# A change to a kernel

A Trainium2 kernel in Tile for eight cores. Each change is traced through the code before it is run; then its result is given, and at the end why.

## The inputs

From the reference program:

~~~python
D_MODEL = 1024
BATCH = 1
SEQ = 2048
DEPTH = 2
CHUNK = 64
N_META = 16
EPS = 1e-6
N_EVEN = (DEPTH + 1) // 2
N_ODD = DEPTH // 2
CONV_W = 4
LRU_WIDTH = D_MODEL
LRU_BLOCKS = 4
LRU_BLOCK = LRU_WIDTH // LRU_BLOCKS
RG_LRU_C = 8.0
SSD_WIDTH = D_MODEL
SSD_HEAD_DIM = 64
SSD_HEADS = SSD_WIDTH // SSD_HEAD_DIM
SSD_GROUPS = 2
SSD_HPG = SSD_HEADS // SSD_GROUPS
SSD_STATE = 128
SSD_CHUNK = CHUNK
SSD_CONV_DIM = SSD_WIDTH + 2 * SSD_GROUPS * SSD_STATE
EVEN_SPLITS = (LRU_WIDTH, 2 * LRU_WIDTH, 2 * LRU_WIDTH + SSD_WIDTH,
               2 * LRU_WIDTH + SSD_WIDTH + SSD_CONV_DIM)
EVEN_IN = 2 * LRU_WIDTH + SSD_WIDTH + SSD_CONV_DIM + SSD_HEADS
EVEN_MIX = LRU_WIDTH + SSD_WIDTH
SB_HEADS = 16
SB_HEAD_DIM = D_MODEL // SB_HEADS
SB_WIDTH = SB_HEADS * SB_HEAD_DIM
SB_BLOCK = 128
ODD_IN = 4 * SB_WIDTH
kernel_name = 'hybrid_rglru_ssd_stickbreaking_meta'
~~~

The reference program's inputs, by name, type and shape, before any split over the cores:

~~~text
x: bfloat16 [1, 2048, 1024]
meta: bfloat16 [16, 1024]
even_norm: bfloat16 [1, 1024]
even_w_in: bfloat16 [1, 1024, 4624]
lru_conv_w: bfloat16 [1, 4, 1024]
lru_conv_b: bfloat16 [1, 1024]
lru_w_a: bfloat16 [1, 4, 256, 256]
lru_b_a: bfloat16 [1, 1024]
lru_w_x: bfloat16 [1, 4, 256, 256]
lru_b_x: bfloat16 [1, 1024]
lru_lambda: bfloat16 [1, 1024]
ssd_conv_w: bfloat16 [1, 4, 1536]
ssd_conv_b: bfloat16 [1, 1536]
ssd_dt_bias: bfloat16 [1, 16]
ssd_a_log: bfloat16 [1, 16]
ssd_d: bfloat16 [1, 16]
ssd_norm: bfloat16 [1, 1024]
even_w_out: bfloat16 [1, 2048, 1024]
odd_norm: bfloat16 [1, 1024]
odd_w_in: bfloat16 [1, 1024, 4096]
odd_w_out: bfloat16 [1, 1024, 1024]
final_norm: bfloat16 [1024]
~~~

## The kernel

This version passes the check below. Parts that the changes do not touch are left out, as marked.

~~~python
from concourse import mybir
import concourse.bass as bass
from concourse.libnrt import ArmIdentity
from concourse.kernels.custom_comms.operand import get_peer_info
BF = mybir.dt.bfloat16
F32 = mybir.dt.float32
AF = mybir.ActivationFunctionType
ALU = mybir.AluOpType
GROUP = [list(range(8))]
L = 272
TT = [(0, 128), (128, 128), (256, 16)]
NWARM = 16
# ... lines 13 to 18 left out
def arm_route(arm):
    me = arm.logical % 8
    base = arm.logical - me
    if me:
        return me, (CORE[base], get_peer_info(arm.pa, CORE[base]).peer_dma_mask)
    return 0, sum(bin(get_peer_info(CORE[base + r], arm.pa).peer_dma_mask).count("1") for r in range(1, 8))
def bc(ap, shape):
    return ap.to_broadcast(shape)
def kernel(tc, ins, outs):
    nc = tc.nc
    out = outs[0]
    V, S, G, T = nc.vector, nc.scalar, nc.gpsimd, nc.tensor
    from contextlib import ExitStack
    with ExitStack() as es:
# ... lines 33 to 40 stand in the diff
        pid_v = nc.vector.partition_id()
        def psj():
            return pj.tile([128, 512], F32, name="psj")
        def psx():
            return px.tile([128, 512], F32, name="psx")
        def pst():
            return pt.tile([128, 1024], BF, name="pst")
        x = ins["x"][0]
        ET = mybir.EngineType
        xt = [keep_p.tile([128, 1024], BF, name=f"xt{i}") for i in range(3)]
        fnb = cp.tile([128, 1024], BF, name="fnb")
        metat = fnb[0:16, :]
        w1 = ins["even_w_in"][0].rearrange("(k p) n -> p k n", p=128)
        wdt = cp.tile([128, 8, 16], BF, name="wdt")
        rowsA = cp.tile([80, 128], BF, name="rowsA")
        rowsB = cp.tile([68, 128], BF, name="rowsB")
        hrow = cp.tile([1, 48], BF, name="hrow")
        wga = cp.tile([128, 8, 256], BF, name="wga")
        wgx = cp.tile([128, 8, 256], BF, name="wgx")
# ... lines 60 to 76 left out
        rl(nc.sync, rowsA[32:40, :], ins["lru_conv_b"][0])
        wc1 = {}
        for c in (8, 6, 7, 0, 1):
            wc1[c] = wchunk(w1[:, :, c * 512:c * 512 + 512])
        nc.sync.dma_start(out=wga[:], in_=ins["lru_w_a"][0].rearrange("b (k p) j -> p (b k) j", p=128))
        nc.sync.dma_start(out=wgx[:], in_=ins["lru_w_x"][0].rearrange("b (k p) j -> p (b k) j", p=128))
        for c in (4, 5, 2, 3):
            wc1[c] = wchunk(w1[:, :, c * 512:c * 512 + 512])
        def w1col(c, k):
            return wc1[c // 4][:, k, (c % 4) * 128:(c % 4) * 128 + 128]
        ident = cp.tile([128, 128], BF, name="ident")
        identf = cp.tile([128, 128], F32, name="identf")
        onesf = cp.tile([128, 128], F32, name="onesf")
        trif = cp.tile([128, 128], F32, name="trif")
# ... lines 91 to 96 stand in the diff
        selb = cp.tile([96, 16, 128], BF, name="selb")
        epst = cp.tile([128, 1], F32, name="epst")
        pws = cp.tile([128, 8], F32, name="pws")
        ftab = cp.tile([128, 8], F32, name="ftab")
        flag = cp.tile([128, 1], F32, name="flag")
        nflag = cp.tile([128, 1], F32, name="nflag")
        LCW, LCB, BA, BX, LAM, SN, ON, SCW, SCB, EN = 0, 32, 40, 48, 56, 64, 72, 80, 128, 140
        prm = cp.tile([128, 160], F32, name="prm")
        def col(b, i):
            return prm[:, b + i:b + i + 1]
        hb = cp.tile([128, 16], F32, name="hb")
        c2 = cp.tile([128, 8], F32, name="c2")
        c2n = cp.tile([128, 8], F32, name="c2n")
        tmp8 = cp.tile([128, 8], F32, name="tmp8")
        hb48 = cp.tile([128, 48], F32, name="hb48")
        nega = cp.tile([128, 16], F32, name="nega")
        dcol = cp.tile([128, 8], F32, name="dcol")
        h1 = keep_p.tile([128, 8, L], BF, name="h1")
# ... lines 115 to 117 left out
        with tc.sbuf_pool(name="l1", bufs=1) as l1, tc.sbuf_pool(name="l1r", bufs=2) as l1r, tc.sbuf_pool(name="l1d", bufs=3) as l1d, tc.manual_schedule(engines={ET.Activation, ET.PE, ET.DVE, ET.Pool}):
# ... lines 119 to 125 left out
            V.memset(selb[:], 0.0)
            V.memset(onesf[:], 1.0)
            V.memset(epst[:], EPS)
            V.memset(onesb[:], 1.0)
# ... lines 130 to 134 left out
            S.activation(tmp8[:, 0:1], epst[:], AF.Exp)
            wsrc = selb[:, 0:4, :].rearrange("p h c -> p (h c)")
            def warm(n):
                w = pst()[:].bitcast(F32)
                for _ in range(n):
                    T.matmul(w, selb[:, 0, :], wsrc, start=True, stop=True)
            warm(NWARM)
            G.affine_select(out=identf[:], in_=onesf[:], pattern=[[-1, 128]], compare_op=ALU.is_equal, fill=0.0, base=0, channel_multiplier=1)
# ... lines 143 to 148 left out
            for q in range(3):
                G.affine_select(out=sel[:], in_=sel[:], pattern=[[-1, 16]], compare_op=ALU.not_equal, fill=1.0, base=-32 * q, channel_multiplier=1)
            V.tensor_copy(flag[:], ftab[:, bass.ds(pid_v, 1)])
            V.tensor_copy(ident[:], identf[:])
            V.tensor_scalar(nflag[:], flag[:], -1.0, 1.0, ALU.mult, ALU.add)
            for i in range(2):
                S.activation(mtf[:, i * 1024:i * 1024 + 1024], xt[i][:, :], AF.Square, scale=1.0 / 32, accum_out=ss[:, i:i + 1])
            V.tensor_scalar(xt[2][0:16, :], xt[2][0:16, :], nflag[0:16, :], None, ALU.mult)
            V.tensor_scalar(metat, metat, flag[0:16, :], None, ALU.mult)
            V.tensor_tensor(xt[2][0:16, :], xt[2][0:16, :], metat, ALU.add)
            S.activation(mtf[0:16, 2048:3072], xt[2][0:16, :], AF.Square, scale=1.0 / 32, accum_out=ss[0:16, 2:3])
            V.tensor_scalar(ss[:, 0:2], ss[:, 0:2], EPS, None, ALU.add)
            G.tensor_tensor(ss[:, 0:2], ss[:, 0:2], pws[:, 0:2], ALU.pow)
            for i in range(2):
                V.tensor_scalar(us[i], xt[i][:], ss[:, i:i + 1], None, ALU.mult)
            V.tensor_scalar(ss[0:16, 2:3], ss[0:16, 2:3], EPS, None, ALU.add)
            G.tensor_tensor(ss[0:16, 2:3], ss[0:16, 2:3], pws[0:16, 0:1], ALU.pow)
            V.tensor_scalar(us[2][0:16, :], xt[2][0:16, :], ss[0:16, 2:3], None, ALU.mult)
            ps = pst()
            T.transpose(ps[:, 0:68], rowsB[:], ident[0:68, 0:68])
            warm(11)
            V.tensor_copy(prm[:, 80:148], ps[:, 0:68])
            G.affine_select(out=trif[:], in_=onesf[:], pattern=[[1, 128]], compare_op=ALU.is_ge, fill=0.0, base=0, channel_multiplier=-1)
            def dg(t):
                diag = l1d.tile([128, 4, 128], BF, name="diag")
                w = prm[:, LCW + t:LCW + t + 25:8] if t < 8 else prm[:, SCW + t - 8:SCW + t - 8 + 37:12]
                G.tensor_tensor(diag[:], ident[:].unsqueeze(1).to_broadcast([128, 4, 128]), w.unsqueeze(2).to_broadcast([128, 4, 128]), ALU.mult)
                return diag
            order = (8, 9, 10, 11, 0, 1, 2, 3, 4, 5, 6, 7)
            sdiag = [dg(8 + order[0]), dg(8 + order[1])]
            for k in range(8):
                if k % 2:
                    ps = psx()[:].bitcast(BF)
                else:
                    ps = pst()[:]
                for i, (o, n) in enumerate(XT):
                    T.transpose(ps[:, o:o + n], us[i][0:n, k * 128:k * 128 + 128], ident[0:n, 0:n])
# ... lines 186 to 207 left out
            def dt_a():
                ps = psx()
                for i, (o, n) in enumerate(TT):
                    for k in range(8):
                        T.matmul(ps[0:n, i * 16:i * 16 + 16], uT[:, k, o:o + n], wdt[:, k, :], start=(k == 0), stop=(k == 7))
                for i, (o, n) in enumerate(TT):
                    V.tensor_tensor(dt[0:n, i, :], ps[0:n, i * 16:i * 16 + 16], hb48[0:n, 0:16], ALU.add)
                V.tensor_scalar(tmp8[:], prm[:, LAM:LAM + 8], -1.0, None, ALU.mult)
                S.activation(dt[:], dt[:], AF.Softplus)
                S.activation(tmp8[:], tmp8[:], AF.Softplus)
# ... lines 218 to 222 left out
            def dt_b():
                ps = psx()
                T.matmul(ps[:, 0:16], trif[:], adt[:, 0, :], start=True, stop=True)
                T.matmul(ps[:, 16:32], onesf[:], adt[:, 0, :], start=True, stop=False)
                T.matmul(ps[:, 16:32], trif[:], adt[:, 1, :], start=False, stop=True)
                T.matmul(ps[0:16, 32:48], onesf[:, 0:16], adt[:, 0, :], start=True, stop=False)
                T.matmul(ps[0:16, 32:48], onesf[:, 0:16], adt[:, 1, :], start=False, stop=False)
                T.matmul(ps[0:16, 32:48], trif[0:16, 0:16], adt[0:16, 2, :], start=False, stop=True)
                T.matmul(ps[:, 48:64], onesf[:], adt[:, 0, :], start=True, stop=False)
                T.matmul(ps[:, 48:64], onesf[:], adt[:, 1, :], start=False, stop=False)
                T.matmul(ps[:, 48:64], onesf[0:16, :], adt[0:16, 2, :], start=False, stop=True)
                return ps
            def dt_b2(ps):
# ... lines 236 to 238 left out
                V.tensor_tensor(dend[:], cum[:, 3:4, :].to_broadcast([128, 3, 16]), cum[:, 0:3, :], ALU.subtract)
                S.activation(dend[:], dend[:], AF.Exp)
                S.activation(etot[:], cum[:, 3, :], AF.Exp)
                V.tensor_scalar(ncum[:], cum[:, 0:3, :], -1.0, None, ALU.mult)
                V.memset(cs[:], 0.0)
            def dt_c():
                ps = psx()
                for i, (o, n) in enumerate(TT):
                    T.transpose(ps[0:16, o:o + n], cum[0:n, i, :], identf[0:n, 0:n])
                return ps
            def dt_c2(ps):
                V.tensor_copy(cT0[:], ps[0:16, 0:L])
                V.tensor_copy(cs[0:16, 0:L], cT0[:])
                V.tensor_tensor(cT[:], cT0[:], cs[0:16, 0:L], ALU.subtract)
                V.tensor_copy(cm[:], cT[:])
                V.tensor_copy(cs[32:48, 0:L], cm[:])
                V.tensor_tensor(cT[:], cT[:], cm[:], ALU.subtract)
# ... lines 256 to 260 left out
            def decay_c():
                ps = psx()
                T.matmul(ps[0:16, 0:256], onesb[0:96, 0:16], csC[:].rearrange("p h t -> p (h t)"), start=True, stop=True)
                V.tensor_tensor(dC[:], ps[0:16, 0:256].rearrange("p (h t) -> p h t", h=16), ncum[0:16, 2, :].unsqueeze(2).to_broadcast([16, 16, 16]), ALU.add)
                V.tensor_scalar(dC[:], dC[:], 0.0, None, ALU.min)
                S.activation(dC[:], dC[:], AF.Exp)
                S.activation(ecT[:], cT0[:], AF.Exp)
            def decay(h):
                ps = psx()
                T.matmul(ps[:, 0:416], selb[:, h, :], cs[:], start=True, stop=False)
                T.matmul(ps[:, 0:416], ident[:], mask[:], start=False, stop=True)
                S.activation(MT[:, h, 0:272], ps[:, 0:272], AF.Exp, bias=ncum[:, 0, h:h + 1])
                S.activation(MT[:, h, 272:416], ps[:, 272:416], AF.Exp, bias=ncum[:, 1, h:h + 1])
            EB = l1.tile([128, 8, L], BF, name="EB")
            def ebro(j):
                ps = psx()
                T.matmul(ps[:, 0:L], selh[:, j, :], ecT[:], start=True, stop=True)
                S.copy(EB[:, j, :], ps[:, 0:L])
# ... lines 279 to 287 left out
            def conv(diag, raw):
                q = psj()
                T.matmul(q[:, 0:L], diag[:, 3, :], raw[:], start=True, stop=False)
                for k in (2, 1, 0):
                    d = 3 - k
                    T.matmul(q[:, d:L], diag[:, k, :], raw[:, 0:L - d], start=False, stop=(k == 0))
# ... lines 294 to 299 left out
            SS = l1.tile([128, 8, 132], BF, name="SS")
            SR = l1.tile([128, 8, 132], BF, name="SR")
            gm = l1.tile([128, 2, 416], BF, name="gm")
            gmC = l1.tile([16, 2, 16], BF, name="gmC")
            def sconv(t, diag, raw, act):
                q = conv(diag, raw)
                if act:
                    S.activation(xbc[:, t, :], q[:, 0:L], AF.Silu, bias=col(SCB, t))
                else:
                    V.tensor_scalar(xbc[:, t, :], q[:, 0:L], col(SCB, t), None, ALU.add)
            def lconv(t, diag, raw):
                q = conv(diag, raw)
                V.tensor_scalar(lx[:, t, :], q[:, 0:L], col(LCB, t), None, ALU.add)
            def gmat(g):
# ... lines 314 to 318 left out
                S.copy(gm[:, g, :], ps[:, 0:416])
                V.tensor_tensor(gmC[:, g, :], ps[0:16, 416:432], trif[0:16, 0:16], ALU.mult)
            def xtok(t):
                ps = pst()
                for i, (o, n) in enumerate(TT):
                    T.transpose(ps[0:n, i * 128:i * 128 + 128], xbc[:, t, o:o + n], ident[:])
                if t >= 8:
                    S.copy(Bt[:, 0:2, (t - 8) * 128:(t - 8) * 128 + 128], ps[:, 0:256].rearrange("p (i c) -> p i c", i=2))
                    S.copy(Bt[0:16, 2, (t - 8) * 128:(t - 8) * 128 + 128], ps[0:16, 256:384])
# ... lines 328 to 402 left out
            with tc.collective(replica_groups=GROUP, shared_outs=[SR[:]], sems=1) as cc:
                inc = cc.remote_dma_broadcast_einops(SR[:], SS[:], remote_sem=cc.sems[0], rearrange="R p S f -> S p R f")
                cc.wait_inc(cc.sems[0], inc, acquire=[SR[:]])
# ... lines 406 to 419 left out
            def gates(t):
# ... lines 421 to 428 left out
                S.activation(tr[:, t, :], p[:, 0:L], AF.Tanh, scale=0.5, bias=hb[:, t:t + 1], accum_out=lsum[:, t:t + 1])
                S.activation(bb[:, t, :], p2[:, 0:L], AF.Tanh, scale=0.5, bias=hb[:, 8 + t:9 + t])
                S.activation(aa[:, t, :], tr[:, t, :], AF.Exp, scale=c2[:, t:t + 1], bias=c2[:, t:t + 1])
                S.activation(th[:, t, :], tr[:, t, :], AF.Tanh, scale=c2n[:, t:t + 1], bias=c2n[:, t:t + 1])
            def gates2(t):
                sq = l1r.tile([128, L], F32, name="sq")
                G.tensor_tensor(sq[:], aa[:, t, :], aa[:, t, :], ALU.mult)
                V.scalar_tensor_tensor(bb[:, t, :], bb[:, t, :], 1.0, lx[:, t, :], ALU.add, ALU.mult)
                V.scalar_tensor_tensor(th[:, t, :], sq[:], 1.0, th[:, t, :], ALU.add, ALU.mult)
            ch = l1.tile([128, 8, 128], F32, name="ch")
            CO = Xe[:, 1].rearrange("p h q -> p (h q)").rearrange("p (j c) -> p j c", j=8)
            SI = l1.tile([128, 8, 128], BF, name="SI")
            et = l1.tile([128, 8, 2], F32, name="et")
            diagD = Xe[:, 0].rearrange("p h q -> p (h q)").rearrange("p (j c) -> p j c", j=8)
            def chain(r):
                if r == 0:
                    V.memset(ch[:, 0, :], 0.0)
                    G.memset(CO[:, 0, :], 0.0)
                    V.tensor_tensor(et[:], SR[:, :, 128:130], SR[:, :, 130:132], ALU.add)
                for a in range(2):
                    V.scalar_tensor_tensor(ch[:, r + 1, a * 64:a * 64 + 64], ch[:, r, a * 64:a * 64 + 64],
                                           et[:, r, a:a + 1], SR[:, r, a * 64:a * 64 + 64], ALU.mult, ALU.add)
                G.tensor_copy(CO[:, r + 1, :], ch[:, r + 1, :])
            def chain_end():
                with tc.collective(replica_groups=GROUP, shared_outs=[SI[:]], sems=1) as cc:
                    inc = cc.remote_dma_broadcast_einops(SI[:], CO, remote_sem=cc.sems[0], rearrange="R p S f -> S p R f")
                    cc.wait_inc(cc.sems[0], inc, acquire=[SI[:]])
# ... lines 456 to 458 left out
            lconv(*lp.pop(0))
# ... lines 460 to 464 left out
            for t in range(2, 8):
                if t + 1 < 8:
                    lp.append((t + 1, ldiag[t + 1], evac(proj(t + 1))))
                    if t + 2 < 8:
                        ldiag.append(dg(t + 2))
                lconv(*lp.pop(0))
# ... lines 471 to 487 left out
            LS = l1.tile([128, 16], F32, name="LS")
            LR = l1.tile([128, 8, 16], F32, name="LR")
            lv = LS[:].rearrange("p (a t) -> p a t", a=2)
            V.tensor_reduce(lpre[:], tr[:, :, 0:16], mybir.AxisListType.X, ALU.add)
            V.scalar_tensor_tensor(lsum[:], lsum[:], 256.0, lpre[:], ALU.add, ALU.subtract)
            V.tensor_tensor(lsum[:], lsum[:], c2[:], ALU.mult)
            S.activation(lv[:, 0, :], lsum[:], AF.Exp)
            for t in range(6, 8):
                gates2(t)
            G.tensor_tensor(diagD, ident[:].unsqueeze(1).to_broadcast([128, 8, 128]), dcol[:].unsqueeze(2).to_broadcast([128, 8, 128]), ALU.mult)
            G.tensor_tensor(Xd[:, 0:2], Xd[:, 0:2], dt[:, 0:2, :].unsqueeze(3).to_broadcast([128, 2, 16, 64]), ALU.mult)
            G.tensor_tensor(Xd[0:16, 2], Xd[0:16, 2], dt[0:16, 2, :].unsqueeze(2).to_broadcast([16, 16, 64]), ALU.mult)
# ... lines 500 to 505 left out
            for t in range(8):
                V.scalar_tensor_tensor(bb[:, t, :], th[:, t, :], 0.5, bb[:, t, :], ALU.mult, ALU.mult)
                V.tensor_tensor_scan(hl[:, t, 0:16], aa[:, t, 0:16], bb[:, t, 0:16], 0.0, ALU.mult, ALU.add)
                V.tensor_scalar(ini[:, t:t + 1], hl[:, t, 15:16], flag[:], None, ALU.mult)
                V.tensor_tensor_scan(hl[:, t, 16:272], aa[:, t, 16:272], bb[:, t, 16:272], ini[:, t:t + 1], ALU.mult, ALU.add)
            V.tensor_copy(lv[:, 1, :], hl[:, :, 271])
            with tc.collective(replica_groups=GROUP, shared_outs=[LR[:]], sems=1) as cc:
                inc = cc.remote_dma_broadcast_einops(LR[:], LS[:], remote_sem=cc.sems[0], repeat="R p f -> S p R f")
                cc.wait_inc(cc.sems[0], inc, acquire=[LR[:]])
            for t in range(8):
                p = proj(16 + t)
                S.activation(zs[:, t, :], p[:, 0:L], AF.Silu)
# ... lines 518 to 521 left out
            def ssq(acc, sq2, first, last):
                if first:
                    acc.append(pst()[:].bitcast(F32))
                    T.matmul(acc[-1][:, 0:8], mask[0:1, 0:128], onesb[0:1, 0:8], start=True, stop=False)
                for i, (o, n) in enumerate(TT):
                    T.matmul(acc[-1][0:n, i:i + 1], sq2[:, o:o + n], onesb[:, 0:1], start=False, stop=False)
                if last:
                    T.matmul(acc[-1][:, 0:8], mask[0:1, 0:128], onesb[0:1, 0:8], start=False, stop=True)
            def rstd_a(pcols, inv):
                rs = l1r.tile([128, 3], F32, name="rs")
                rh = l1r.tile([128, 2, 3], BF, name="rh")
                V.tensor_scalar(rs[:], pcols, inv, EPS, ALU.mult, ALU.add)
                G.tensor_tensor(rs[:], rs[:], pws[:, 0:3], ALU.pow)
                V.tensor_copy(rh[:, 0, :], rs[:])
                V.tensor_tensor(rh[:, 1, :], rs[:], rh[:, 0, :], ALU.subtract)
                return rh
            def rstd_b(rh):
                pb = psx()
                for i, (o, n) in enumerate(TT):
                    for q in range(2):
                        T.matmul(pb[:, o:o + n], rh[0:n, q, i:i + 1].to_broadcast([n, 128]), ident[0:n, 0:n], start=(q == 0), stop=(q == 1))
                return pb
            rbs = l1.tile([128, 2, L], F32, name="rbs")
            def ynorm(g, rh):
                rb = rstd_b(rh)
                S.copy(rbs[:, g, :], rb[:, 0:L])
# ... lines 548 to 552 left out
            def carries():
# ... lines 554 to 558 left out
                V.tensor_tensor_scan(fl(chh), fl(ca), fl(cb), 0.0, ALU.mult, ALU.add)
                V.tensor_tensor(ini[:], ini[:], chh[:, :, bass.ds(pid_v, 1)].rearrange("p t o -> p (t o)"), ALU.add)
            def lscan(j):
                V.tensor_tensor_scan(hl[:, j, 16:272], aa[:, j, 16:272], bb[:, j, 16:272], ini[:, j:j + 1], ALU.mult, ALU.add)
                G.tensor_tensor(mixed[:, j, :], hl[:, j, :], gs[:, j, :], ALU.mult)
            sqs = []
            for j in range(8):
# ... lines 566 to 581 left out
                V.tensor_tensor(t1[:], yd[:, 0:L], t1[:], ALU.add)
                G.tensor_tensor(yb[:, j, :], t1[:], zs[:, j, :], ALU.mult)
                p = proj(8 + j)
                S.activation(gs[:, j, :], p[:, 0:L], AF.Silu)
                sq2 = l1r.tile([128, L], BF, name="sq2")
                S.activation(sq2[:], yb[:, j, :], AF.Square)
                sqs.append(sq2)
# ... lines 589 to 602 left out
            for half in range(2):
                wc.append([wchunk(wo1[:, kk * 8:kk * 8 + 8, half * 512:half * 512 + 512]) for kk in range(2)])
            nc.sync.dma_start(out=fnb[:], in_=ins["final_norm"][:].unsqueeze(0).to_broadcast([128, 1024]))
            pgl = []
            def wout(p, d, ks, last):
                for k in ks:
                    T.matmul(p[:, 0:L], wc[d // 4][k // 8][:, k % 8, (d % 4) * 128:(d % 4) * 128 + 128], mixed[:, k, :], start=False, stop=last and k == ks[-1])
            def wres(p, d):
                for i, (o, n) in enumerate(XT):
                    T.matmul(p[:, o:o + n], xt[i][0:n, d * 128:d * 128 + 128], ident[0:n, 0:n], start=(i == 0), stop=False)
            prev = None
            ph = {}
            for d in range(3):
                ph[d] = psj()
                wres(ph[d], d)
                wout(ph[d], d, list(range(8)), False)
                if d == 1:
                    ynorm(1, rh1)
            for d in range(8):
                if d < 3:
                    p = ph[d]
                    wout(p, d, list(range(8, 16)), True)
                else:
                    p = psj()
                    wres(p, d)
                    wout(p, d, list(range(16)), True)
                S.activation(u2[:, d, :], p[:, 0:L], AF.Copy, scale=col(ON, d))
                sq2 = l1r.tile([128, L], BF, name="sq2")
                S.activation(sq2[:], p[:, 0:L], AF.Square)
                V.tensor_copy(h1[:, d, :], p[:, 0:L])
                if prev is not None:
                    ssq(pgl, prev, d == 1, False)
                prev = sq2
# ... lines 636 to 641 stand in the diff
        w2 = ins["odd_w_in"][0].rearrange("(k p) n -> p k n", p=128)
        l2 = es.enter_context(tc.sbuf_pool(name="l2", bufs=1))
        if True:
            kvS = l2.tile([128, 8, 2, L], BF, name="kvS")
            kvR = l2.tile([128, 8, 2, L], BF, name="kvR")
            qS = l2.tile([128, 8, 256], BF, name="qS")
            qR = l2.tile([128, 8, 256], BF, name="qR")
            g2 = l2.tile([128, 8, 256], BF, name="g2")
            wc2 = {}
            for c in (2, 3, 4, 5, 0, 1, 6, 7):
                wc2[c] = wchunk(w2[:, :, c * 512:c * 512 + 512])
            def proj2(c, lo):
                p = psj()
                for k in range(8):
                    T.matmul(p[:, 0:L - lo], wc2[c // 4][:, k, (c % 4) * 128:(c % 4) * 128 + 128], u2[:, k, lo:L], start=(k == 0), stop=(k == 7))
                return p
            def norm2():
                rs = l2.tile([128, 3], F32, name="rs2")
                rh = l2.tile([128, 2, 3], BF, name="rh2")
                V.tensor_scalar(rs[:], pg[:, 0:3], 1.0 / 1024, EPS, ALU.mult, ALU.add)
                G.tensor_tensor(rs[:], rs[:], pws[:, 0:3], ALU.pow)
                V.tensor_copy(rh[:, 0, :], rs[:])
                V.tensor_tensor(rh[:, 1, :], rs[:], rh[:, 0, :], ALU.subtract)
                pb = psx()
                for i, (o, n) in enumerate(TT):
                    for q in range(2):
                        T.matmul(pb[:, o:o + n], rh[0:n, q, i:i + 1].to_broadcast([n, 128]), ident[0:n, 0:n], start=(q == 0), stop=(q == 1))
                S.copy(r2[:], pb[:, 0:L])
                S.mul(r2q[:], pb[:, 16:272], 0.125)
            kvp = [proj2(8 + j, 0) for j in range(3)]
            norm2()
            for kv in range(2):
                for j in range(8):
                    p = kvp[j] if kv == 0 and j < 3 else proj2(8 + 8 * kv + j, 0)
                    V.tensor_tensor(kvS[:, j, kv, :], p[:, 0:L], r2[:], ALU.mult)
            for j in range(8):
                p = proj2(j, 16)
                V.tensor_tensor(qS[:, j, :], p[:, 0:256], r2q[:], ALU.mult)
            with tc.collective(replica_groups=GROUP, shared_outs=[kvR[:], qR[:]], sems=2) as cc:
                inc = cc.remote_dma_broadcast_einops(kvR[:], kvS[:], remote_sem=cc.sems[0], rearrange="R p S a f -> S p R a f")
# ... lines 682 to 847 stand in the diff
                    V.tensor_scalar(ssum[:, 0:1], ssum[:, 0:1], EPS, None, ALU.add)
                    G.tensor_tensor(ssum[:, 0:1], ssum[:, 0:1], pws[:, 0:1], ALU.pow)
                    for c in range(2):
                        V.scalar_tensor_tensor(fin[:, i, c * 512:c * 512 + 512], ph[c][:], ssum[:, 0:1], fnb[:, c * 512:c * 512 + 512], ALU.mult, ALU.mult)
                    for arm in tc.SwitchCoreId((mybir.EngineType.Pool, mybir.EngineType.SP), n=128):
                        me, mask = arm_route(arm)
                        if me:
                            pa, m = mask
                            cc.remote_dma(fall[:, i, me - 1, :], fin[:, i, :], remote_sem=cc.sems[i], pid=pa.pnc, routing_id=pa.rid, dma_engine_mask=m)
                        else:
                            if i == 0:
                                cc.wait_entry_barrier(synchronizes=[fall[:]])
                            nc.sync.dma_start(out=outr[i, :, 0, :], in_=fin[:, i, :])
                            cc.wait_inc(cc.sems[i], mask, acquire=[fall[:, i, :, :]])
                            nc.sync.dma_start(out=outr[i, :, 1:8, :], in_=fall[:, i, :, :])
~~~

## The check

Each version is built for the chip and then run in the instruction-level simulator with its race detector on. The run must end, and the outputs must be finite and agree with the reference within bounds. A version can fail by a data race, a semaphore race, a deadlock, NaN or inf, wrong values, a read of memory that it has not written, or a refusal by the build. The simulator fills memory that was never written with NaN and refuses most reads of bytes that still belong to an earlier tile. Tile gives a tile its slot at its first write; tiles of one tag take their slots in the order in which the code first writes them, while other ready work may be reordered; a deadlock over slots is found when the kernel is built. The race detector takes semaphore waits and drains, with what follows from them, as order. Queue order serves between TensorE's matmuls and transposes, except in the row-tile case below; on another engine it does not order a compute instruction's write after an earlier compute instruction's read, whatever the distance. It also counts as data races, when nothing orders them, two engines on one PSUM bank and 32-partition quadrant, reads included; two matmuls from different row tiles of one tiling mode into one bank and quadrant; and two Pool instructions in which different Q7 cores both read or both write the same 16 partitions, the cores being counted from each operand's start partition. A wait on an engine's compute instruction covers its earlier compute instructions. Most reads of SBUF or PSUM bytes last written under another tensor's name are refused, padding included.

## Change 1, to the kernel above

~~~diff
--- before.py
+++ after.py
@@ -33,8 +33,8 @@
         cp = es.enter_context(tc.sbuf_pool(name="const", bufs=1))
         wp = es.enter_context(tc.sbuf_pool(name="wts", bufs=5))
         keep_p = es.enter_context(tc.sbuf_pool(name="keep", bufs=1))
-        pt = es.enter_context(tc.psum_pool(name="pt", bufs=2))
         e1s = ExitStack()
+        pt = e1s.enter_context(tc.psum_pool(name="pt", bufs=2))
         pj = e1s.enter_context(tc.psum_pool(name="pj", bufs=4))
         px = e1s.enter_context(tc.psum_pool(name="px", bufs=2))
         pid_s = nc.sync.partition_id()
@@ -91,6 +91,7 @@
         onesb = cp.tile([128, 128], BF, name="onesb")
         mneg = cp.tile([128, 128], BF, name="mneg")
         mask = cp.tile([128, 416], BF, name="mask")
+        mmeta = cp.tile([128, 512], BF, name="mmeta")
         ntri = cp.tile([128, 128], BF, name="ntri")
         nones = cp.tile([128, 128], BF, name="nones")
         sel = cp.tile([96, 16], BF, name="sel")
@@ -636,6 +637,8 @@
             ssq(pgl, prev, False, True)
             pg = pgl[0]
             V.memset(nones[:], -1.0)
+            G.memset(mmeta[:], 0.0)
+            G.affine_select(out=mmeta[:], in_=mmeta[:], pattern=[[0, 512]], compare_op=ALU.is_ge, fill=-30000.0, base=15, channel_multiplier=-1)
             G.affine_select(out=ntri[:], in_=nones[:], pattern=[[-1, 128]], compare_op=ALU.is_ge, fill=0.0, base=0, channel_multiplier=1)
             G.memset(mneg[:], 0.0)
             G.affine_select(out=mneg[:], in_=mneg[:], pattern=[[1, 128]], compare_op=ALU.is_gt, fill=-30000.0, base=0, channel_multiplier=-1)
@@ -682,166 +685,214 @@
                 inc2 = cc.remote_dma_broadcast_einops(qR[:], qS[:], remote_sem=cc.sems[1], rearrange="R p S f -> S p R f")
                 cc.wait_inc(cc.sems[0], inc, acquire=[kvR[:]])
                 cc.wait_inc(cc.sems[1], inc2, acquire=[qR[:]])
+            qf = qR[:].rearrange("p r (h t) -> p r h t", h=2)
             for j in range(8):
                 p = proj2(24 + j, 16)
                 V.tensor_tensor(g2[:, j, :], p[:, 0:256], r2[:, 16:272], ALU.mult)
-            S.activation(g2[:], g2[:], AF.Silu)
+                if j % 2:
+                    S.activation(g2[:, j - 1:j + 1, :], g2[:, j - 1:j + 1, :], AF.Silu)
             wo2 = ins["odd_w_out"][0].rearrange("(k p) n -> p k n", p=128)
             wc3 = [wchunk(wo2[:, :, c * 512:c * 512 + 512]) for c in range(2)]
+            def kofs(b):
+                return (0, 0) if b == 16 else (b // 2, 16 + 128 * (b % 2))
             vt = l2.tile([128, 17, 128], BF, name="vt")
-            for b4 in range(4):
+            for b4 in range(0, 17, 4):
+                bs = range(b4, min(b4 + 4, 17))
                 ps = pst()
-                for b in range(4 * b4, 4 * b4 + 4):
-                    o = 16 + 128 * (b % 2)
-                    T.transpose(ps[:, (b % 4) * 128:(b % 4) * 128 + 128], kvR[:, b // 2, 1, o:o + 128], ident[:])
-                V.tensor_copy(vt[:, 4 * b4:4 * b4 + 4, :], ps[:, 0:512].rearrange("p (b c) -> p b c", b=4))
-            ps = pst()
-            T.transpose(ps[0:16, 0:128], kvR[:, 0, 1, 0:16], ident[:])
-            V.tensor_copy(vt[0:16, 16, :], ps[0:16, 0:128])
-            oS = l2.tile([128, 2048], BF, name="oS")
-            oR = l2.tile([128, 8, 256], BF, name="oR")
-            qf = qR[:].rearrange("p r t -> p (r t)")
+                for b in bs:
+                    r, o = kofs(b)
+                    T.transpose(ps[:, (b % 4) * 128:(b % 4) * 128 + 128], kvR[:, r, 1, o:o + 128], ident[:])
+                V.tensor_copy(vt[:, b4:b4 + len(bs), :], ps[:, 0:128 * len(bs)].rearrange("p (b c) -> p b c", c=128))
             e1s.close()
-            with tc.psum_pool(name="pz", bufs=2) as pz, tc.psum_pool(name="po", bufs=2) as po_p, tc.sbuf_pool(name="l2a", bufs=1) as l2a, tc.sbuf_pool(name="l2r", bufs=3) as l2r:
-                def kcols(b, a):
-                    if b == 16:
-                        return kvR[64 * a:64 * a + 64, 0, 0, 0:16]
-                    o = 16 + 128 * (b % 2)
-                    return kvR[64 * a:64 * a + 64, b // 2, 0, o:o + 128]
-                def zmm(b, lo, hi, stop):
-                    m = 16 if b == 16 else 128
+            oS = [l2.tile([128, 8, 128], BF, name=f"oS{h}") for h in range(2)]
+            oR = [l2.tile([128, 8, 128], BF, name=f"oR{h}") for h in range(2)]
+            with tc.psum_pool(name="pz", bufs=3) as pz, tc.psum_pool(name="po", bufs=2) as po_p, tc.sbuf_pool(name="l2a", bufs=1) as l2a, tc.sbuf_pool(name="l2r", bufs=2) as l2r, tc.manual_schedule(engines={ET.Activation, ET.PE, ET.DVE, ET.Pool}):
+                S.preload_act_table_set("natural_log_exp_and_others")
+                seq = list(range(0, 16, 2)) + list(range(3, 16, 2)) + [1]
+                sp3 = l2a.tile([128, 13, 2, 384], BF, name="sp3")
+                ws = l2a.tile([128, 13, 2, 128], BF, name="ws")
+                def keys(i):
+                    return [i, i - 1, i - 2] if i >= 3 else list(range(i, -1, -1)) + [16]
+                def scores(z, s, b, q, stop):
+                    r, o = kofs(b)
+                    n = q.shape[-1] if len(q.shape) == 2 else q.shape[1] * q.shape[2]
+                    for a in range(2):
+                        T.matmul(z[:, a, s:s + n], kvR[64 * a:64 * a + 64, r, 0, o:o + 128], q[64 * a:64 * a + 64], start=(s == 0), stop=stop)
+                zt, zct, spt, wt_, pot = {}, {}, {}, {}, {}
+                def allz(z, i):
+                    for s, b in enumerate(keys(i)):
+                        scores(z, 128 * s, b, qf[:, i // 2, i % 2, :], False)
+                def diag(z, i, stop):
+                    if i < 3:
+                        for a in range(2):
+                            T.matmul(z[:, a, 128 * (i + 1):128 * (i + 2)], ident[:], mmeta[:, 0:128], start=False, stop=False)
+                    for a in range(2):
+                        T.matmul(z[:, a, 0:128], ident[:], mneg[:], start=False, stop=stop)
+                def st_z(n):
+                    i = seq[n]
+                    kb = keys(i)
                     z = pz.tile([128, 2, 512], F32, name="z")
-                    diag = b < 16 and lo == 128 * b
+                    allz(z, i)
+                    if n >= 2:
+                        allz(zt[n - 2], seq[n - 2])
+                    diag(z, i, True)
+                    zt[n] = z
+                    w = 128 * len(kb)
+                    zc = l2r.tile([128, 2, 512], F32, name="zc")
+                    V.tensor_scalar(zc[:, :, 0:w], z[:, :, 0:w], 80.0, None, ALU.min)
+                    zct[n] = zc
+                def st_sp(n):
+                    i = seq[n]
+                    w = 128 * len(keys(i))
+                    zc = zct.pop(n)
+                    ln = l2r.tile([128, 2, 512], BF, name="ln")
+                    S.activation(zc[:, :, 0:w], zc[:, :, 0:w], AF.Exp)
+                    S.activation(ln[:, :, 0:w], zc[:, :, 0:w], AF.Ln, bias=1.0)
+                    if i >= 3:
+                        sp = sp3[:, i - 3]
+                    else:
+                        sp = l2r.tile([128, 2, 512], BF, name="sp0")[:, :, 0:w]
+                    V.tensor_tensor(sp, zt[n][:, :, 0:w], ln[:, :, 0:w], ALU.max)
+                    if i >= 3:
+                        G.tensor_tensor(ws[:, i - 3], sp[:, :, 0:128], sp[:, :, 128:256], ALU.add)
+                        G.tensor_tensor(ws[:, i - 3], ws[:, i - 3], sp[:, :, 256:384], ALU.add)
+                    spt[n] = sp
+                def st_w(n):
+                    i = seq[n]
+                    k = len(keys(i))
+                    z, sp = zt.pop(n), spt.pop(n)
+                    if n >= 14:
+                        allz(z, i)
+                    diag(z, i, False)
                     for a in range(2):
-                        T.matmul(z[0:m, a, 0:hi - lo], kcols(b, a), qf[64 * a:64 * a + 64, lo:hi], start=True, stop=stop and not diag)
-                    if diag:
+                        T.matmul(z[:, a, 0:128 * k], ntri[:], sp[:, a, :], start=False, stop=False)
+                        for d in range(1, k):
+                            T.matmul(z[:, a, 128 * d:128 * k], nones[:], sp[:, a, 0:128 * (k - d)], start=False, stop=(d == k - 1))
+                    w = l2r.tile([128, 2, 512], BF, name="w")
+                    S.activation(w[:, :, 0:128 * k], z[:, :, 0:128 * k], AF.Exp)
+                    wt_[n] = w
+                def st_o(n):
+                    i = seq[n]
+                    w = wt_.pop(n)
+                    kb = keys(i)
+                    po = po_p.tile([128, 512], F32, name="po")
+                    for s, b in enumerate(kb):
                         for a in range(2):
-                            T.matmul(z[:, a, 0:128], ident[:], mneg[:], start=False, stop=stop)
-                    return z
-                def rng(b):
-                    lo = 0 if b == 16 else 128 * b
-                    return lo, min(lo + 384, 2048)
-                spw = l2a.tile([128, 17, 2, 384], BF, name="spw")
-                order = list(range(15, -1, -1)) + [16]
-                for b in order:
-                    lo, hi = rng(b)
-                    m = 16 if b == 16 else 128
-                    z = zmm(b, lo, hi, True)
-                    S.activation(spw[0:m, b, :, 0:hi - lo], z[0:m, :, 0:hi - lo], AF.Softplus)
-                po = {}
-                for bi, b in enumerate(order):
-                    if bi == 5:
-                        wsum = l2a.tile([128, 13, 2, 128], BF, name="wsum")
-                        V.tensor_tensor(wsum[:], spw[:, 3:16, :, 0:128], spw[:, 2:15, :, 128:256], ALU.add)
-                        V.tensor_tensor(wsum[:], wsum[:], spw[:, 1:14, :, 256:384], ALU.add)
-                        wv = wsum[:].rearrange("p i a t -> p (i a) t")
-                        pc = pz.tile([128, 2, 512], F32, name="z")
-                        for q in range(26):
-                            T.matmul(pc[:, 0, q:q + 1], wv[:, q, :], onesb[:, 0:1], start=True, stop=True)
-                        live = l2a.tile([128, 26], F32, name="live")
-                        nlive = l2a.tile([128, 1], F32, name="nlive")
-                        V.tensor_scalar(live[:], pc[:, 0, 0:26], 106.0, 0.0, ALU.is_lt, ALU.add, accum_out=nlive[:])
-                        pc2 = pz.tile([128, 2, 512], F32, name="z")
-                        T.matmul(pc2[0:1, 0, 0:1], nlive[:], onesf[:, 0:1], start=True, stop=True)
-                        nl = l2a.tile([1, 1], mybir.dt.int32, name="nl")
-                        V.tensor_copy(nl[:], pc2[0:1, 0, 0:1])
-                    lo, hi = rng(b)
-                    n = hi - lo
-                    m = 16 if b == 16 else 128
-                    z = zmm(b, lo, hi, False)
-                    for a in range(2):
-                        T.matmul(z[0:m, a, 0:n], ntri[0:m, 0:m], spw[0:m, b, a, 0:n], start=False, stop=(n <= 128))
-                        for nb in ((0, 1, 2) if b == 16 else (b + 1, b + 2)):
-                            o = 128 * nb - lo
-                            if o < n:
-                                T.matmul(z[0:m, a, o:n], nones[:, 0:m], spw[:, nb, a, 0:n - o], start=False, stop=(o + 128 >= n))
-                    w = l2r.tile([128, 2, 384], BF, name="w")
-                    S.activation(w[0:m, :, 0:n], z[0:m, :, 0:n], AF.Exp)
-                    c = lo
-                    while c < hi:
-                        g = c // 512
-                        e = min(hi, 512 * g + 512)
-                        if g not in po:
-                            po[g] = po_p.tile([128, 512], F32, name="po")
-                            T.matmul(po[g][:], mask[0:1, 0:128], selb[0:1, 0:4, :], start=True, stop=False)
-                        last = (b == 16) if g == 0 else (b == 4 * g - 2)
+                            T.matmul(po[64 * a:64 * a + 64, 0:128], vt[:, b, 64 * a:64 * a + 64], w[:, a, 128 * s:128 * s + 128], start=(s == 0), stop=(s == len(kb) - 1))
+                    pot[n] = po
+                def st_ev(n):
+                    i = seq[n]
+                    V.tensor_copy(oS[i % 2][:, i // 2, :], pot.pop(n)[:, 0:128])
+                nls = []
+                def chk_a(h):
+                    pc = po_p.tile([128, 512], F32, name="po")
+                    n = 0
+                    for i in range(4 if h == 0 else 3, 16, 2):
                         for a in range(2):
-                            T.matmul(po[g][64 * a:64 * a + 64, c - 512 * g:e - 512 * g], vt[0:m, b, 64 * a:64 * a + 64], w[0:m, a, c - lo:e - lo], start=False, stop=last)
-                        if last:
-                            S.copy(oS[:, 512 * g:512 * g + 512], po[g][:])
-                        c = e
-                cnt = nc.values_load(nl[0:1, 0:1], min_val=0, max_val=4096, skip_runtime_bounds_check_because="count of at most 3328")
-                with tc.If(cnt > 0):
-                    acc = l2a.tile([128, 2, 512], F32, name="acc")
-                    ah = l2a.tile([128, 2, 512], BF, name="ah")
-                    al = l2a.tile([128, 2, 512], BF, name="al")
-                    for g in range(4):
-                        V.memset(acc[:], 0.0)
-                        t0 = 512 * g
-                        pof = None
-                        blocks = list(range(4 * g, -1, -1)) + [16]
-                        for bi, b in enumerate(blocks):
-                            m = 16 if b == 16 else 128
-                            i0 = max(4 * g, 3 if b == 16 else b + 3)
-                            lo, n = 128 * i0 - t0, 512 - (128 * i0 - t0)
-                            if bi == 0:
-                                pre = range(i0, 4 * g + 4)
-                            elif b != 16 and b + 3 >= 4 * g:
-                                pre = [b + 3]
-                            else:
-                                pre = []
-                            for i in pre:
-                                if i < 3:
-                                    continue
-                                cc_ = 128 * i - t0
-                                V.tensor_tensor(acc[:, :, cc_:cc_ + 128], spw[:, i, :, 0:128], spw[:, i - 1, :, 128:256], ALU.add)
-                                V.tensor_tensor(acc[:, :, cc_:cc_ + 128], acc[:, :, cc_:cc_ + 128], spw[:, i - 2, :, 256:384], ALU.add)
-                            V.tensor_copy(ah[:, :, lo:], acc[:, :, lo:])
-                            V.tensor_tensor(al[:, :, lo:], acc[:, :, lo:], ah[:, :, lo:], ALU.subtract)
-                            z = pz.tile([128, 2, 512], F32, name="z")
-                            for a in range(2):
-                                T.matmul(z[0:m, a, 0:n], kcols(b, a), qf[64 * a:64 * a + 64, t0 + lo:t0 + 512], start=True, stop=True)
-                            spf = l2r.tile([128, 2, 512], BF, name="spf")
-                            S.activation(spf[0:m, :, 0:n], z[0:m, :, 0:n], AF.Softplus)
-                            z = pz.tile([128, 2, 512], F32, name="z")
-                            for a in range(2):
-                                T.matmul(z[0:m, a, 0:n], kcols(b, a), qf[64 * a:64 * a + 64, t0 + lo:t0 + 512], start=True, stop=False)
-                                T.matmul(z[0:m, a, 0:n], ntri[0:m, 0:m], spf[0:m, a, 0:n], start=False, stop=False)
-                                T.matmul(z[0:m, a, 0:n], nones[:, 0:m], ah[:, a, lo:], start=False, stop=False)
-                                T.matmul(z[0:m, a, 0:n], nones[:, 0:m], al[:, a, lo:], start=False, stop=True)
-                            wf = l2r.tile([128, 2, 512], BF, name="wf")
-                            S.activation(wf[0:m, :, 0:n], z[0:m, :, 0:n], AF.Exp)
-                            po1 = po_p.tile([128, 512], F32, name="po")
-                            for a in range(2):
-                                T.matmul(po1[64 * a:64 * a + 64, 0:n], vt[0:m, b, 64 * a:64 * a + 64], wf[0:m, a, 0:n], start=True, stop=True)
-                            if pof is None:
-                                pof = l2a.tile([128, 512], F32, name="pof")
-                                V.memset(pof[:], 0.0)
-                            V.tensor_tensor(pof[:, lo:], pof[:, lo:], po1[:, 0:n], ALU.add)
-                            if b != 16:
-                                V.tensor_tensor(acc[:, :, lo:], acc[:, :, lo:], spf[:, :, 0:n], ALU.add)
-                        V.tensor_tensor(oS[:, t0:t0 + 512], oS[:, t0:t0 + 512], pof[:], ALU.add)
+                            T.matmul(pc[:, n:n + 1], ws[:, i - 3, a, :], onesb[:, 0:1], start=True, stop=True)
+                            n += 1
+                    live = l2a.tile([128, 16], F32, name=f"live{h}")
+                    nlive = l2a.tile([128, 1], F32, name=f"nlive{h}")
+                    V.tensor_scalar(live[:, 0:n], pc[:, 0:n], 106.0, 0.0, ALU.is_lt, ALU.add, accum_out=nlive[:])
+                    nls.append((pc, nlive))
+                def chk_b(h):
+                    pc, nlive = nls[h]
+                    T.matmul(pc[0:1, 64:65], nlive[:], onesf[:, 0:1], start=True, stop=True)
+                    nl = l2a.tile([1, 1], mybir.dt.int32, name=f"nl{h}")
+                    V.tensor_copy(nl[:], pc[0:1, 64:65])
+                    nls[h] = nl
+                def far(h):
+                    cnt = nc.values_load(nls[h][0:1, 0:1], min_val=0, max_val=4096, skip_runtime_bounds_check_because="count of at most 1792")
+                    z = pz.tile([128, 2, 512], F32, name="z")
+                    po1 = po_p.tile([128, 512], F32, name="po")
+                    with tc.If(cnt > 0):
+                        for g in range(2):
+                            V.memset(acc[:], 0.0)
+                            V.memset(pof[:], 0.0)
+                            seen = 4 * g + 4
+                            for b in list(range(2 * (4 * g + 3) + h - 3, -1, -1)) + [16]:
+                                r0 = max(4 * g, ((0 if b == 16 else b) + 4 - h) // 2)
+                                lo = 128 * (r0 - 4 * g)
+                                n = 512 - lo
+                                for r in range(r0, seen):
+                                    c, i = 128 * (r - 4 * g), 2 * r + h - 3
+                                    V.tensor_tensor(acc[:, :, c:c + 128], sp3[:, i, :, 0:128], sp3[:, i, :, 128:256], ALU.add)
+                                    V.tensor_tensor(acc[:, :, c:c + 128], acc[:, :, c:c + 128], sp3[:, i, :, 256:384], ALU.add)
+                                seen = min(seen, r0)
+                                V.tensor_copy(ah[:, :, 0:n], acc[:, :, lo:])
+                                V.tensor_tensor(al[:, :, 0:n], acc[:, :, lo:], ah[:, :, 0:n], ALU.subtract)
+                                def far_z(stop):
+                                    scores(z, 0, b, qf[:, r0:4 * g + 4, h, :], stop and b != 16)
+                                    if b == 16:
+                                        for a in range(2):
+                                            T.matmul(z[:, a, 0:n], ident[:], mmeta[:, 0:n], start=False, stop=stop)
+                                far_z(True)
+                                V.tensor_scalar(zcf[:, :, 0:n], z[:, :, 0:n], 80.0, None, ALU.min)
+                                S.activation(zcf[:, :, 0:n], zcf[:, :, 0:n], AF.Exp)
+                                S.activation(wf[:, :, 0:n], zcf[:, :, 0:n], AF.Ln, bias=1.0)
+                                V.tensor_tensor(spf[:, :, 0:n], z[:, :, 0:n], wf[:, :, 0:n], ALU.max)
+                                far_z(False)
+                                for a in range(2):
+                                    T.matmul(z[:, a, 0:n], ntri[:], spf[:, a, 0:n], start=False, stop=False)
+                                    T.matmul(z[:, a, 0:n], nones[:], ah[:, a, 0:n], start=False, stop=False)
+                                    T.matmul(z[:, a, 0:n], nones[:], al[:, a, 0:n], start=False, stop=True)
+                                S.activation(wf[:, :, 0:n], z[:, :, 0:n], AF.Exp)
+                                for a in range(2):
+                                    T.matmul(po1[64 * a:64 * a + 64, 0:n], vt[:, b, 64 * a:64 * a + 64], wf[:, a, 0:n], start=True, stop=True)
+                                V.tensor_tensor(pof[:, lo:], pof[:, lo:], po1[:, 0:n], ALU.add)
+                                if b != 16:
+                                    V.tensor_tensor(acc[:, :, lo:], acc[:, :, lo:], spf[:, :, 0:n], ALU.add)
+                            of = oS[h][:, 4 * g:4 * g + 4, :].rearrange("p r t -> p (r t)")
+                            V.tensor_tensor(of, of, pof[:], ALU.add)
+                acc = l2a.tile([128, 2, 512], F32, name="acc")
+                zcf = l2a.tile([128, 2, 512], F32, name="zcf")
+                ah = l2a.tile([128, 2, 512], BF, name="ah")
+                al = l2a.tile([128, 2, 512], BF, name="al")
+                spf = l2a.tile([128, 2, 512], BF, name="spf")
+                wf = l2a.tile([128, 2, 512], BF, name="wf")
+                pof = l2a.tile([128, 512], F32, name="pof")
+                def period(n):
+                    for st, k in ((st_z, n + 1), (st_sp, n), (st_w, n - 1), (st_o, n - 2), (st_ev, n - 2)):
+                        if 0 <= k < 16:
+                            st(k)
+                for n in range(-1, 12):
+                    period(n)
+                    if n == 9:
+                        chk_a(0)
+                    if n == 10:
+                        chk_b(0)
+                far(0)
+                with tc.collective(replica_groups=GROUP, shared_outs=[oR[0][:], oR[1][:]], sems=2) as cc:
+                    incs = [cc.remote_dma_broadcast_einops(oR[0][:], oS[0][:], remote_sem=cc.sems[0], rearrange="R p S f -> S p R f")]
+                    for n in range(12, 18):
+                        period(n)
+                        if n == 15:
+                            chk_a(1)
+                        if n == 16:
+                            chk_b(1)
+                    far(1)
+                    incs.append(cc.remote_dma_broadcast_einops(oR[1][:], oS[1][:], remote_sem=cc.sems[1], rearrange="R p S f -> S p R f"))
+                    for h in range(2):
+                        cc.wait_inc(cc.sems[h], incs[h], acquire=[oR[h][:]])
             pj = es.enter_context(tc.psum_pool(name="pj2", bufs=4))
-            with tc.collective(replica_groups=GROUP, shared_outs=[oR[:]], sems=1) as cc:
-                inc = cc.remote_dma_broadcast_einops(oR[:], oS[:].rearrange("p (r c) -> p r c", r=8), remote_sem=cc.sems[0], rearrange="R p S f -> S p R f")
-                cc.wait_inc(cc.sems[0], inc, acquire=[oR[:]])
-            og = l2.tile([128, 8, 256], BF, name="og")
-            V.tensor_tensor(og[:], oR[:], g2[:], ALU.mult)
             l3 = es.enter_context(tc.sbuf_pool(name="l3", bufs=1))
             l3r = es.enter_context(tc.sbuf_pool(name="l3r", bufs=2))
+            og = l3.tile([128, 2, 8, 128], BF, name="og")
             fin = l3.tile([128, 2, 1024], BF, name="fin")
             fall = l3.tile([128, 2, 7, 1024], BF, name="fall")
             outr = out[0].rearrange("(r i p) n -> i p r n", r=8, i=2)
-            with tc.collective(replica_groups=GROUP, shared_outs=[fall[:]], sems=2) as cc:
+            with tc.collective(replica_groups=GROUP, shared_outs=[fall[:]], sems=2) as cc, tc.manual_schedule(engines={ET.Activation, ET.PE, ET.DVE, ET.Pool}):
                 for i in range(2):
+                    V.tensor_tensor(og[:, i], oR[i][:], g2[:, :, 128 * i:128 * i + 128], ALU.mult)
                     ph = [psj(), psj()]
                     o = 16 + 128 * i
                     ssum = l3.tile([128, 2], F32, name=f"fs{i}")
                     for c in range(2):
+                        for d in range(4):
+                            T.matmul(ph[c][:, d * 128:d * 128 + 128], h1[:, 4 * c + d, o:o + 128], ident[:], start=(d == 0), stop=False)
+                    for c in range(2):
                         for j in range(8):
-                            T.matmul(ph[c][:], og[:, j, 128 * i:128 * i + 128], wc3[c][:, j, :], start=(j == 0), stop=False)
-                        for d in range(4):
-                            T.matmul(ph[c][:, d * 128:d * 128 + 128], h1[:, 4 * c + d, o:o + 128], ident[:], start=False, stop=(d == 3))
+                            T.matmul(ph[c][:], og[:, i, j, :], wc3[c][:, j, :], start=False, stop=(j == 7))
                         junk = l3r.tile([128, 512], BF, name="junk2")
                         S.activation(junk[:], ph[c][:], AF.Square, scale=1.0 / 32, accum_out=ssum[:, c:c + 1])
                     V.tensor_tensor(ssum[:, 0:1], ssum[:, 0:1], ssum[:, 1:2], ALU.add)
~~~

### Trace

1. The hunks, in order.
 - `pt` moves from `es` to `e1s`: two PSUM banks are now freed at `e1s.close()`.
 - `mmeta` is a new const tile, 512 bf16, 1024 bytes per partition.
 - `mmeta` is filled by two Pool instructions beside `nones`.
 - `qf` is now a 4-D view `p r h t`, and the Silu of `g2` runs per pair of j.
 - `vt` is built for 17 blocks in groups of four.
 - `oS` and `oR` become two tiles each, [128, 8, 128].
 - The window phase is rewritten as a pipeline over 16 query blocks: `pz` has three slots of two banks, `po` two of one, and `zc`, `ln`, `w`, `sp0` have two slots each.
 - The check and the far path become `chk_a/chk_b/far` per parity. One collective with two semaphores carries the output, and `far(1)` sits inside it.
 - `og` moves to `l3`, the last collective goes under `manual_schedule`, and the residual matmuls come first.

2. PSUM banks. Before: `pt` 2 + `pj` 4 + `px` 2 = 8. After `e1s.close()`: `pz` is 3 × 4096 bytes = 6 banks, plus `po` 2, which makes 8. Does anything use `pst`, `psx` or `pg` after the close? `norm2` reads `pg` earlier, the `vt` loop stands before `e1s.close()`, and the last block calls only `psj`, rebound to `pj2`, four banks, after `pz` and `po` are gone. No such use is printed.

3. `mmeta`: the value 15 − p is ≥ 0 for p = 0..15, so zeros stay there and rows 16..127 get −30000. Both writers are on Pool with the same start partition, so each Q7 core works on its own rows; Tile tracks the dependency between them. Readers are `ident` matmuls far later.

4. `vt`: b4 = 0, 4, 8, 12 have four blocks each; b4 = 16 has one, `ps[:, 0:128]` into `vt[:, 16:17, :]`. `kofs(16)` = (0, 0), so block 16 takes columns 0:128 of core 0: the 16 meta keys plus 112 ordinary keys. Are those 112 counted twice? Key rows 16..127 get −30000 from `mmeta`; then `exp` gives 0, `Ln` with bias 1 gives 0, `max(z, 0)` gives 0, and the later weight is 0. All finite, and `vt` row 16 is fully written, so 0 meets no NaN.

5. Order of blocks: `seq` = 0,2,…,14, 3,5,…,15, 1. Widths: i=0 has keys [0,16], 256 columns; i=1, 384; i=2 has [2,1,0,16], 512; i≥3, 384. The meta slot is `128*(i+1)`: 128, 256, 384, the last slot in each case.

6. Accumulation. `scores` uses start only at s = 0. The Trainium skill's PSUM page says a `first_mm` matmul clears the whole bank's bits on the written quadrants, and that a matmul onto clear bits overwrites; so s = 128, 256, 384 overwrite stale data. `z[:, a]` is one 2 KiB bank, so the two 64-row tiles never share a bank. `diag` then adds; its final stop covers only 128 columns, but that page gives `last_mm` no effect.

7. The recompute. Is z redone before softplus has read it? Period n runs `st_z(n+1)`, which redoes `zt[n-1]`; `st_sp(n-1)` ran in period n−1, and Tile makes that write wait for its reads. First trips: period −1 makes z0; period 0 makes z1 and runs sp0; period 1 makes z2, redoes z0, then `st_w(0)`. Last: z13 is redone by `st_z(15)`; z14 and z15 have no `st_z(16)`, `st_z(17)`, and `if n >= 14: allz(z, i)` supplies them. `diag(z, i, False)` follows the fresh start, so the mask enters once.

8. Suffix sums: for k = 3, `ntri` covers 0:384; d=1 adds sp blocks 0,1 to slots 1,2; d=2 adds block 0 to slot 2. Each slot gets all nearer blocks. With k = 2 the d loop runs once. Operand widths agree, since `sp` has 128k columns.

9. Could slots deadlock, with four engines held to written order? In period n z(n+1) needs the slot of z(n−2), whose last reader, the Exp of `st_w(n-2)`, is in period n−1. `zc(n+1)` needs `zc(n-1)`, last read by Ln in period n−1. `w(n-1)` needs `w(n-3)`, consumed by `st_o` in period n−1. `sp0` serves n = 0, 1, 15. `max(n)` on Vector waits for Ln(n) on Scalar, which waits for `zc(n)`, written a period earlier. Every wait points back.

10. `po`: `pc` is first written after period 9 and released after `chk_b` in period 10; period 10's `po(8)` takes the other slot. At `far(0)`, z12 and z11 are live and z10 is released in period 11, so the far z has a third slot and `po1` a free one.

11. Check coverage: h=0 takes i = 4..14, 12 columns; h=1 takes i = 3..15, 14 columns, up to 1792 counts. Even `ws` ends at n=7, before `chk_a(0)` at 9; odd `ws` ends at n=14, before period 15's `chk_a(1)`. Each single-column matmul has start=True; the clear touches bits, not data, so earlier columns survive.

12. Far loop, g=0, h=1: first b = 4, r0 = (4+3)//2 = 3, lo 384, n 128, window sum for i=7 at `sp3` index 4. b=3: r0 = 3, `range(3, 3)` is empty. b=2: r0 = 2 adds i=5. b=0 and b=16: r0 = 1, i=3, index 0. h=0 ends at r0 = 2, i=4, index 1. g=1, h=0 starts b = 11, r0 = 7. Rows below r0 keep a zero `pof` through its memset. The 3-D moving operand of `n` = 128·R columns goes into a 2-D output of equal count. `acc` gains `spf` only when b ≠ 16, the last trip. Correct whether or not the branch is taken.

13. Operand rules: `V.tensor_tensor(sp, zt[n]…, ln…, ALU.max)` has one PSUM input; the Pool adds see SBUF only. Exp and Ln share the preloaded set. The min at 80 keeps Exp at about 5.5e34, finite. Whether `preload_act_table_set` exists, and how `tc.If` behaves under `manual_schedule`, the Trainium skill does not say; no printed line shows a conflict.

14. Collective: the first broadcast follows `far(0)`, and `oS[0]` was last evacuated at period 9 (n=7), so nothing writes it later. `oS[1]` receives n=15 in period 17, then `far(1)`, then the second broadcast. Separate semaphores, each waited with its own increment and acquiring its own `oR[h]`; all cores follow the same order, and the branches contain no remote step.

15. Layout: block i = 2r + h goes to `oS[h][:, r, :]`, so core r receives its half h in `oR[h]`, matching `og[:, i]` and `g2[:, :, 128*i:…]`. The residual starts at d=0 per bank, d=1..3 overwrite clear bits, then eight full matmuls add. In the tail the root's wait for i=0 needs only the peers' i=0 sends, which precede their i=1 work, so Pool order makes no cycle.

16. Space: `l2a` is about 45 KB and `l2r` 20 KB against about 43 and 17 before, less the 4 KB `og` and plus 1 KB `mmeta`; growth is small. The l1 total cannot be formed from the printed lines.

17. Weighing: no fault emerged. The riskiest access is the rewrite of `zt[n-2]`; `V.tensor_tensor(sp, zt[n]…)` one period earlier, with Tile's tracked dependency, closes it. Residual risk lies in the conditional under manual scheduling and in l1 space. The forecast is a pass.

Verdict before the run: it passes the check (chance of passing: 73 in 100).

### Result

The version passed the check.

## Why change 1 passed

A near version deadlocked:

~~~text
concourse.bass_interp.DeadlockException: Deadlock detected!
Tile z_2740 (needed by I-2727, BassTileConditionalBlock from kernel.py::804) is waiting for a slot of tag 'z' (without tag= or offset=, a tile's tag is its name) of pool 'pz' (bufs=3); only 2 of that tag's slots are held (by z_2651, z_2687), but this control-flow block can't start until as many are free as its body uses.
If the tiles on a line above must be live at the same time, raise bufs= for their tag or give some of them another tag.
[cut]
~~~

From that version to this one (the hunks that bear on the fault; 3 others are left out):

~~~diff
--- before.py
+++ after.py
@@ -802,11 +804,7 @@
                 def far(h):
                     cnt = nc.values_load(nls[h][0:1, 0:1], min_val=0, max_val=4096, skip_runtime_bounds_check_because="count of at most 1792")
+                    z = pz.tile([128, 2, 512], F32, name="z")
+                    po1 = po_p.tile([128, 512], F32, name="po")
                     with tc.If(cnt > 0):
-                        acc = l2a.tile([128, 2, 512], F32, name="acc")
-                        ah = l2a.tile([128, 2, 512], BF, name="ah")
-                        al = l2a.tile([128, 2, 512], BF, name="al")
-                        spf = l2a.tile([128, 2, 512], BF, name="spf")
-                        wf = l2a.tile([128, 2, 512], BF, name="wf")
-                        pof = l2a.tile([128, 512], F32, name="pof")
                         for g in range(2):
                             V.memset(acc[:], 0.0)
@@ -824,7 +822,15 @@
                                 V.tensor_copy(ah[:, :, 0:n], acc[:, :, lo:])
                                 V.tensor_tensor(al[:, :, 0:n], acc[:, :, lo:], ah[:, :, 0:n], ALU.subtract)
-                                z = pz.tile([128, 2, 512], F32, name="z")
-                                scores(z, 0, b, qf[:, r0:4 * g + 4, h, :], False)
-                                softplus(spf[:, :, 0:n], z, n, l2r)
+                                def far_z(stop):
+                                    scores(z, 0, b, qf[:, r0:4 * g + 4, h, :], stop and b != 16)
+                                    if b == 16:
+                                        for a in range(2):
+                                            T.matmul(z[:, a, 0:n], ident[:], mmeta[:, 0:n], start=False, stop=stop)
+                                far_z(True)
+                                V.tensor_scalar(zcf[:, :, 0:n], z[:, :, 0:n], 80.0, None, ALU.min)
+                                S.activation(zcf[:, :, 0:n], zcf[:, :, 0:n], AF.Exp)
+                                S.activation(wf[:, :, 0:n], zcf[:, :, 0:n], AF.Ln, bias=1.0)
+                                V.tensor_tensor(spf[:, :, 0:n], z[:, :, 0:n], wf[:, :, 0:n], ALU.max)
+                                far_z(False)
                                 for a in range(2):
                                     T.matmul(z[:, a, 0:n], ntri[:], spf[:, a, 0:n], start=False, stop=False)
@@ -832,5 +838,4 @@
                                     T.matmul(z[:, a, 0:n], nones[:], al[:, a, 0:n], start=False, stop=True)
                                 S.activation(wf[:, :, 0:n], z[:, :, 0:n], AF.Exp)
-                                po1 = po_p.tile([128, 512], F32, name="po")
                                 for a in range(2):
                                     T.matmul(po1[64 * a:64 * a + 64, 0:n], vt[:, b, 64 * a:64 * a + 64], wf[:, a, 0:n], start=True, stop=True)
~~~

The riskiest place is `far(0)`. After period 11, `st_z` has made z0 to z12 and `st_w` has consumed up to z10, so z11 and z12 hold two of the three `pz` slots. Their last readers run in periods 12 and 13, after the conditional, and `tc.manual_schedule` keeps Scalar, PE, Vector and Pool in written order. The block must therefore start with one slot.

It can, because `far` now makes a single `z = pz.tile([128, 2, 512], F32, name="z")` before `with tc.If(cnt > 0):` and reuses it on every trip. `po1` likewise takes one `po` slot, and both are free there: po(9) is evacuated in period 11 and `chk_b(0)` is done.

The near version made a new `z` inside the `b` loop. Its message gives the rule: the control-flow block "can't start until as many are free as its body uses", with 2 of 3 slots held. Many `z` tiles rotate in that body, so it asks for more than the one slot left free. The two holders are likely z11 and z12, which could be freed only by work written after the block. The build found that cycle, so nothing reached a chip.

The trace in hindsight. Step 10 decided it: "z12 and z11 are live and z10 is released in period 11, so the far z has a third slot and `po1` a free one". The recount agrees: `st_w(10)` runs in period 11. The step did not state that a conditional needs its body's slots free before it starts; that rule comes from the near version's message. Step 9 covers only the straight pipeline. Step 13 left `preload_act_table_set` and `tc.If` under `manual_schedule` open; the pass settles that the build takes both. Step 16 could not total l1, which rests on left-out lines; the build found room.

To carry over. When a pipelined schedule is cut by a conditional, count the slots of each tag that other tiles still hold at that point against the tiles the body uses, wherever they are made: the block starts only once other tiles leave free the slots its body needs, and where `tc.manual_schedule` keeps the written order, a holder released only by work written after the block never frees one.
